# A change to a kernel

A Trainium2 kernel in Tile for eight cores. Each change is traced through the code before it is run; then its result is given, and at the end why.

## The inputs

From the reference program:

~~~python
D_MODEL = 2048
BATCH = 1
SEQ = 512
DEPTH = 1
GRID_W = 64
CTX_LEN = 256
MLA_HEADS = 8
MLA_NOPE = 128
MLA_ROPE = 64
MLA_QK_DIM = MLA_NOPE + MLA_ROPE
MLA_V = 128
MLA_Q_RANK = 512
MLA_KV_RANK = 256
NA_HEADS = 8
NA_HEAD_DIM = 128
NA_KH = 8
NA_KW = 16
MLA_OUT = MLA_HEADS * MLA_V
NA_WIDTH = NA_HEADS * NA_HEAD_DIM
MIX_WIDTH = MLA_OUT + NA_WIDTH
IN_MLA = MLA_Q_RANK + MLA_KV_RANK + MLA_ROPE
IN_WIDTH = IN_MLA + 3 * NA_WIDTH
N_EXPERTS = 16
EC_CAPACITY_FACTOR = 2
D_EXPERT = 1024
ROPE_THETA = 10000.0
EPS = 1e-6
Q_BLOCK = 128
N_MOD = 6
MLA_SCALE = MLA_QK_DIM ** -0.5
NA_SCALE = NA_HEAD_DIM ** -0.5
kernel_name = "hybrid_mla_natten_ec_moe_dit"
_drawn_inputs = setup_float32
def setup_float32(seed: int = 0) -> dict:
    key = jax.random.key(0)
    ks = jax.random.split(key, 32)
    f32 = jnp.float32
    D = D_MODEL
    def nrm(k, shape, scale):
        return jax.random.normal(k, shape, f32) * scale
    def gain(k, shape):
        return 1.0 + 0.02 * jax.random.normal(k, shape, f32)
    return {
        "x": nrm(ks[0], (BATCH, SEQ, D), 1.0),
        "c": nrm(ks[1], (BATCH, D), 1.0),
        "ctx": nrm(ks[2], (BATCH, CTX_LEN, D), 1.0),
        "c_ctx": nrm(ks[3], (D,), 1.0),
        "w_mod": nrm(ks[4], (DEPTH, D, N_MOD * D), 0.5 * D ** -0.5),
        "b_mod": nrm(ks[5], (DEPTH, N_MOD * D), 0.01),
        "g_norm1": gain(ks[6], (DEPTH, D)),
        "w_in": nrm(ks[7], (DEPTH, D, IN_WIDTH), D ** -0.5),
        "g_qa": gain(ks[8], (DEPTH, MLA_Q_RANK)),
        "w_qb": nrm(ks[9], (DEPTH, MLA_Q_RANK, MLA_HEADS * MLA_QK_DIM), MLA_Q_RANK ** -0.5),
        "g_kva": gain(ks[10], (DEPTH, MLA_KV_RANK)),
        "w_kvb": nrm(ks[11], (DEPTH, MLA_KV_RANK, MLA_HEADS * (MLA_NOPE + MLA_V)), MLA_KV_RANK ** -0.5),
        "g_q_mla": gain(ks[12], (DEPTH, MLA_QK_DIM)),
        "g_k_mla": gain(ks[13], (DEPTH, MLA_QK_DIM)),
        "g_q_na": gain(ks[14], (DEPTH, NA_HEAD_DIM)),
        "g_k_na": gain(ks[15], (DEPTH, NA_HEAD_DIM)),
        "rpb_na": nrm(ks[16], (DEPTH, NA_HEADS, 2 * NA_KH - 1, 2 * NA_KW - 1), 0.1),
        "g_out_mla": gain(ks[17], (DEPTH, MLA_OUT)),
        "g_out_na": gain(ks[18], (DEPTH, NA_WIDTH)),
        "w_out": nrm(ks[19], (DEPTH, MIX_WIDTH, D), MIX_WIDTH ** -0.5),
        "g_norm2": gain(ks[20], (DEPTH, D)),
        "w_router": nrm(ks[21], (DEPTH, D, N_EXPERTS), D ** -0.5),
        "w_gate": nrm(ks[22], (DEPTH, N_EXPERTS, D, D_EXPERT), D ** -0.5),
        "w_up": nrm(ks[23], (DEPTH, N_EXPERTS, D, D_EXPERT), D ** -0.5),
        "w_down": nrm(ks[24], (DEPTH, N_EXPERTS, D_EXPERT, D), D_EXPERT ** -0.5),
    }
def setup_float32(seed=0):
    import zlib
    import numpy as np
    out = dict(_drawn_inputs(seed))
    spreads = {}
    factors = {'b_mod': 3.359,
     'g_norm1': 8.0,
     'g_qa': 8.0,
     'g_kva': 8.0,
     'g_q_mla': 8.0,
     'g_k_mla': 8.0,
     'g_q_na': 8.0,
     'g_k_na': 8.0,
     'rpb_na': 8.0,
     'g_out_mla': 8.0,
     'g_out_na': 8.0,
     'g_norm2': 8.0}
    for name, (base, spread) in spreads.items():
        noise = np.random.default_rng([zlib.crc32(name.encode()), seed]).standard_normal(out[name].shape)
        drawn = base * np.exp(spread * noise) if base else spread * noise
        out[name] = __import__('jax').numpy.asarray(drawn.astype(out[name].dtype))
    for name, factor in factors.items():
        out[name] = (out[name] * factor).astype(out[name].dtype)
    return out
def setup_inputs():
    return {k: jnp.asarray(v).astype(jnp.bfloat16) for k, v in setup_float32(0).items()}
~~~

## The kernel

This version passes the check below. Parts that the changes do not touch are left out, as marked.

~~~python
import numpy as np
import ml_dtypes
import concourse.bass as bass
from concourse import mybir
BF = mybir.dt.bfloat16
H = mybir.dt.float16
F32 = mybir.dt.float32
A = mybir.AluOpType
AF = mybir.ActivationFunctionType
AX = mybir.AxisListType.X
EPS = 1e-6
ALL = ("core_a", "core_b", "hbm")
GRP = [list(range(8))]
def input_shard_spec():
    return {
        "w_qb": (None, None, ALL),
        "w_kvb": (None, None, ALL),
        "rpb_na": (None, ALL, None, None),
        "g_out_mla": (None, ALL),
        "g_out_na": (None, ALL),
        "w_out": (None, None, ALL),
        "g_norm2": (None, ALL),
# ... lines 23 to 26 left out
    }
def _tables():
    p = np.arange(128)
    inv = 10000.0 ** (-np.arange(16, dtype=np.float64) / 16)
# ... lines 31 to 35 left out
    ac = np.where(isrow, 0.0, c[None, :] * inv[f % 16][:, None])
    def ab(fn, sign):
        a = np.where(isrow, fn(ar) * sign, 0.0)
        b = np.where(isrow, 0.0, fn(ac) * sign)
        return np.concatenate([a, b], axis=1)
# ... lines 41 to 43 left out
    tq = np.where(quarter < 2, ab(np.cos, one), ab(np.sin, qs))
    tk1 = ab(np.cos, one)
    tk2 = ab(np.sin, np.where(quarter == 0, 1.0, -1.0))
# ... lines 47 to 49 left out
    col = 0
# ... lines 51 to 67 left out
class _Mem:
    SIZE = {BF: 2, H: 2, F32: 4}
    def __init__(self, pool, total):
        self.pool, self.holes, self.used = pool, [(0, total)], {}
    def alloc(self, shape, dt, name, top=False):
# ... lines 73 to 83 left out
        t = self.pool.tile(shape, dt, name=name, offset=off)
        self.used[t.tensor.name] = (off, off + n)
        return t
    def fits(self, n, spare=0):
        return any(b - a >= n for a, b in self.holes) and sum(b - a for a, b in self.holes) >= n + spare
    def free(self, *tiles):
        for t in tiles:
            self.holes.append(self.used.pop(t.tensor.name))
        self.holes.sort()
        out = []
        for a, b in self.holes:
            if out and out[-1][1] == a:
                out[-1] = (out[-1][0], b)
            else:
                out.append((a, b))
        self.holes = out
def kernel(tc, ins, outs):
    nc = tc.nc
    out = outs[0]
    rope_d, mask_d, selm_d = [nc.inline_tensor(a, name=n) for a, n in zip(_tables(), ("ropec", "maskc", "selmc"))]
    pid = nc.sync.partition_id()
    x, ctx, w_in, w_mod = ins["x"], ins["ctx"], ins["w_in"], ins["w_mod"]
    sync_dep = mybir.DependencyInfo(mybir.DependencyClass.Sync, mybir.DependencyReason.DATA)
    with tc.sbuf_pool(name="all", bufs=1, reuse_waits="tile") as G, tc.tile_pool(name="dram", bufs=1, space=bass.MemoryType.DRAM) as DR, tc.psum_pool(name="ps", bufs=1) as PS:
        mem = _Mem(G, 206 * 1024)
        gt, free = mem.alloc, mem.free
        def b1(dt=F32, n=512):
            return PS.tile([128, n], dt, name="b1", tag="b1", bufs=4)
        def b2(n=1024):
            return PS.tile([128, n], F32, name="b2", tag="b2", bufs=2)
        def after(ins_, dep):
            tc.add_manual_dep(ins_.ins, dep.ins.name, sync_dep, reason="order of the loads")
            return ins_
        line = []
        def queue(d):
            if len(line) >= 3:
                after(d, line[-3])
            line.append(d)
            return d
        every_mod = gt([128, 8, 8], F32, "every_mod")
        every_h = [gt([128, 8, 4, 96], H, f"every_h{q}") for q in range(4)]
        every_p = gt([128, 8, 768], H, "every_p")
        every_on = gt([128, 8, 260], F32, "every_on")
        every_om = gt([128, 8, 260], F32, "every_om")
# ... lines 128 to 134 left out
        nc.vector.memset(prmB[:], 0.0)
        bm = ins["b_mod"]
        nc.scalar.dma_start(out=prmA[0:16, :], in_=ins["c"][0, :].rearrange("(a b) -> a b", b=128))
        nc.scalar.dma_start(out=prmA[16:32, :], in_=ins["c_ctx"][:].rearrange("(a b) -> a b", b=128))
        nc.scalar.dma_start(out=prmA[36:52, :], in_=ins["g_norm1"][0, :].rearrange("(a b) -> a b", b=128))
        wq_s = gt([128, 4, 192], BF, "wq_s")
        wkv_s = gt([128, 2, 256], BF, "wkv_s")
        ropec = gt([128, 216], F32, "ropec_s")
        maskt = gt([128, 1280], BF, "maskt")
        nc.scalar.dma_start(out=wq_s[:], in_=ins["w_qb"][0].rearrange("(k p) c -> p k c", p=128))
        nc.scalar.dma_start(out=maskt[:], in_=mask_d[:, :])
        nc.scalar.dma_start(out=wkv_s[:], in_=ins["w_kvb"][0].rearrange("(k p) c -> p k c", p=128))
        nc.scalar.dma_start(out=ropec[:], in_=rope_d[:, :])
        xt = gt([96, 2048], BF, "xt")
        wm = [gt([128, 16, 256], BF, f"wm{ch}") for ch in range(2)]
        for ch in range(2):
            nc.sync.dma_start(out=prmA[32 + 2 * ch:34 + 2 * ch, :], in_=bm[0, bass.ds(pid * 256 + 2048 * ch, 256)].rearrange("(a b) -> a b", b=128))
        nc.sync.dma_start(out=xt[0:64, :], in_=x[0, bass.ds(pid * 64, 64), :])
        nc.sync.dma_start(out=xt[64:96, :], in_=ctx[0, bass.ds(pid * 32, 32), :])
        def load_mod(ch, t, k0, k1):
            return nc.sync.dma_start(out=t[:, k0:k1, :], in_=w_mod[0, 128 * k0:128 * k1, bass.ds(pid * 256 + 2048 * ch, 256)].rearrange("(k p) c -> p k c", p=128))
        for k in (0, 8):
            for ch in range(2):
                load_mod(ch, wm[ch], k, k + 8)
        wi = gt([128, 16, 512], BF, "wi")
        def load_wi(i):
            off = (0, 832, 832 + 1024, 832 + 2048)[i]
            return nc.sync.dma_start(out=wi[:, :, 128 * i:128 * i + 128], in_=w_in[0, :, bass.ds(pid * 128 + off, 128)].rearrange("(k p) c -> p k c", p=128))
# ... lines 163 to 173 left out
        padt = gt([15, 64], BF, "padt")
        nc.vector.memset(padt[:], 0.0)
        nc.sync.dma_start(out=padt[:, 16:47], in_=ins["rpb_na"][0, 0])
        padd = DR.tile([15, 64], BF, name="padd")
# ... lines 178 to 181 left out
        idh = gt([128, 128], H, "idh")
# ... lines 183 to 211 left out
        free(tid, tdx, tcol)
        def rsq(o, i, scale, eps, lbias, tmp):
            nc.scalar.activation(tmp, i, AF.Ln, bias=eps, scale=scale)
            nc.scalar.activation(o, tmp, AF.Exp, bias=lbias, scale=-0.5)
# ... lines 216 to 225 left out
        qa_c, kva_c = colB[:, 16:20], colB[:, 20:22]
        gqn, gkn, gqr, gkr, gqna, gkna, gom, gon = (colB[:, i:i + 1] for i in range(22, 30))
# ... lines 228 to 230 left out
        loaded = {}
        def prefetch(n, spare=0):
            for _ in range(n):
                if not pend or not mem.fits(8192, spare):
                    return
                nm, j, c = pend.pop(0)
                t = gt([128, 16, 256], BF, f"e_{nm}{j}{c}", top=True)
                if nm == "w_down":
                    v = t[:].rearrange("p k f -> p (k f)").rearrange("p (k f) -> p k f", k=8)
                    src = ins[nm][0, j, :, 512 * c:512 * c + 512].rearrange("(k p) f -> p k f", p=128)
                else:
                    v, src = t[:], ins[nm][0, j, :, 256 * c:256 * c + 256].rearrange("(k p) f -> p k f", p=128)
                n_ = v.shape[1] // 2
                for h_ in range(2):
                    queue(nc.sync.dma_start(out=v[:, n_ * h_:n_ * h_ + n_, :], in_=src[:, n_ * h_:n_ * h_ + n_, :]))
                loaded[nm, j, c] = (t, v)
        with tc.collective(replica_groups=GRP, shared_outs=[t[:] for t in shared], sems=len(shared)) as cc:
            sems = {t.tensor.name: s for t, s in zip(shared, cc.sems)}
            def bcast(dst, src, **kw):
                s = sems[dst.tensor.name]
                cc.remote_dma_broadcast_einops(dst[:], src, remote_sem=s, **kw)
                trig = cc.last_trigger
                cc.wait_inc(s, 16, acquire=[dst[:]])
                return trig
# ... lines 255 to 307 left out
            nc.vector.tensor_copy(colB[96:128, 24:26], colB[0:32, 24:26])
            free(prmB)
            def hl(k):
                return every_h[k // 4][:, :, k % 4, 0:64].rearrange("p r (b c) -> p b r c", c=16)
            def hc(k):
                return every_h[k // 4][:, :, k % 4, 64:96]
            bias3 = gt([128, 8, 48], BF, "bias3")
            pa = padd[:]
            for r in range(8):
                src = bass.AP(tensor=pa.tensor, offset=pa.offset + r * 64, ap=[[1, 16], [64, 8], [1, 48]])
                nc.sync.dma_start(out=bias3[16 * r:16 * r + 16, :, :], in_=src)
            pp, pk, pq = b2(768), b2(768), b1()
            def proj(dst, w0, k, with_ctx):
                nc.tensor.matmul(dst[:, 0:512].rearrange("p (b r c) -> p b r c", b=4, r=8), wi[:, k, w0:w0 + 128], hl(k), start=k == 0, stop=k == 15)
                if with_ctx:
                    nc.tensor.matmul(dst[:, 512:768].rearrange("p (r c) -> p r c", r=8), wi[:, k, w0:w0 + 128], hc(k), start=k == 0, stop=k == 15)
            for q in range(4):
                for k in range(4 * q, 4 * q + 4):
                    proj(pp, 0, k, True)
            p_own = gt([128, 768], H, "p_own")
            nc.vector.tensor_copy(p_own[:, 0:512], pp[:, 0:512])
            nc.scalar.copy(p_own[:, 512:768], pp[:, 512:768])
            t_p = bcast(every_p, p_own[:], repeat="R p f -> S p R f")
            wq = gt([128, 4, 256], H, "wq")
            wkv = gt([128, 2, 256], H, "wkv")
            for k in range(4):
                g = qa_c[:, k:k + 1]
                nc.vector.tensor_scalar(wq[:, k, 0:192], wq_s[:, k, :], g, None, A.mult)
                nc.vector.tensor_scalar(wq[:, k, 192:224], wq_s[:, k, 160:192], g, None, A.mult)
                nc.vector.tensor_scalar(wq[:, k, 224:256], wq_s[:, k, 128:160], g, None, A.mult)
            for k in range(2):
                nc.vector.tensor_scalar(wkv[:, k, :], wkv_s[:, k, :], kva_c[:, k:k + 1], None, A.mult)
            tq = gt([128, 512], F32, "tq")
            tk1 = gt([128, 512], F32, "tk1")
            tk2 = gt([128, 512], F32, "tk2")
            for i, (t, gcol) in enumerate(((tq, gqr), (tk1, gkr), (tk2, gkr))):
                o = 72 * i
                t4 = t[:].rearrange("p (b r c) -> p b r c", b=4, r=8)
                for b in range(4):
                    nc.vector.tensor_tensor(out=t4[:, b], in0=ropec[:, o:o + 8].unsqueeze(2).to_broadcast([128, 8, 16]), in1=ropec[:, o + 8 + 16 * b:o + 24 + 16 * b].unsqueeze(1).to_broadcast([128, 8, 16]), op=A.add)
                nc.vector.tensor_scalar(t[:], t[:], gcol, None, A.mult)
            gqk = gt([128, 1], F32, "gqk")
            nc.vector.tensor_tensor(out=gqk[:], in0=gqn, in1=gkn, op=A.mult)
            nab = gt([128, 1280], BF, "nab")
            col = 0
            for b in range(4):
                d0, d1 = (0 if b else 1), (3 if b < 3 else 2)
                n = (d1 - d0) * 128
                nc.vector.tensor_tensor(out=nab[:, col:col + n].rearrange("p (d r c) -> p d r c", r=8, c=16), in0=maskt[:, col:col + n].rearrange("p (d r c) -> p d r c", r=8, c=16), in1=bias3[:].rearrange("p r (d c) -> p d r c", c=16)[:, d0:d1], op=A.add)
                col += n
            free(wq_s, wkv_s, maskt, bias3, padt)
            def later_mod(chs):
                for ch in chs:
                    wm.append(gt([128, 16, 256], BF, f"wm{ch}"))
                    for k in (0, 8):
                        queue(after(load_mod(ch, wm[ch], k, k + 8), t_p))
            queue(after(load_wi(1), t_p))
            queue(after(load_wi(3), t_p))
            later_mod((2, 3))
            wo = gt([128, 16, 256], BF, "wo")
            wos = ins["w_out"][0].rearrange("(k p) c -> p k c", p=128)
            for k in (8, 0):
                queue(after(nc.sync.dma_start(out=wo[:, k:k + 8, :], in_=wos[:, k:k + 8, :]), t_p))
# ... lines 371 to 419 left out
            zku = gt([128, 768], F32, "zku")
            nc.vector.tensor_tensor(out=zku[:], in0=zk[:], in1=rkv[:], op=A.mult)
            sz = gt([128, 768], BF, "sz")
            nc.scalar.activation(sz[:], zku[:], AF.Square)
            ps1 = b2(768)
            for (u, v) in halves:
                nc.tensor.matmul(ps1[:, u:v], ones_b[0:64, :], spe[:, u:v], start=True, stop=False)
                nc.tensor.matmul(ps1[:, u:v], ones_b[:], sz[:, u:v], start=False, stop=True)
            qz = gt([128, 2, 512], F32, "qz")
            nc.vector.tensor_tensor(out=qz[:, 1, :], in0=zq[:, 512:1024], in1=tq[:], op=A.mult)
            nc.vector.tensor_scalar(qz[:, 0, :], zq[:, 0:512], gqk[:], None, A.mult)
            sq_ps = b1()
            nc.tensor.matmul(sq_ps[:], ones_b[:], szq[:, 0, :], start=True, stop=False)
            nc.tensor.matmul(sq_ps[:], ones_b[0:64, :], szq[0:64, 1, :], start=False, stop=True)
            scq = b1()
            for k in range(4):
                nc.tensor.matmul(scq[:], ones_b[:], sqp[:, k, :], start=k == 0, stop=k == 3)
            scq_s = gt([128, 512], F32, "scq_s")
            nc.scalar.activation(scq_s[:], scq[:], AF.Copy, scale=EPS * 192.0 / 512.0)
            nc.vector.tensor_tensor(out=scq_s[:], in0=scq_s[:], in1=sq_ps[:], op=A.add)
            rqm = gt([128, 512], F32, "rqm")
            rsq(rqm[:], scq_s[:], 1.0 / 192, eps2_c, ls192, lnq[:])
            rk_m = gt([128, 768], F32, "rk_m")
            rsq(rk_m[:], ps1[:], 1.0 / 192, eps_c, zero_c, lnt[:])
            qm = gt([128, 2, 512], H, "qm")
            km = gt([128, 2, 768], H, "km")
            kr = b2(768)
# ... lines 447 to 459 left out
            for t in range(6):
                for k in range(2):
                    nc.tensor.matmul(pvm[:, 128 * t:128 * t + 128], evp[:, 4 + k, 128 * t:128 * t + 128], wkv[:, k, 128:256], start=k == 0, stop=k == 1)
            vm = gt([128, 6, 128], H, "vm")
            nc.vector.tensor_tensor(out=vm[:], in0=pvm[:].rearrange("p (t d) -> p t d", t=6), in1=rv[:, 1, 0:6].unsqueeze(2).to_broadcast([128, 6, 128]), op=A.mult)
            for k in range(16):
                proj(pq, 128, k, False)
            vn = gt([128, 6, 128], H, "vn")
            qn_f = gt([128, 512], F32, "qn_f")
            nc.scalar.copy(qn_f[:], pq[:])
            pv = b2(768)
            for k in range(16):
                proj(pv, 384, k, True)
            vnT = gt([128, 768], H, "vnT")
            nc.scalar.copy(vnT[:], pv[:])
            tpv = b1(H, 1024)
            for t in range(6):
                nc.tensor.transpose(tpv[:, 128 * t:128 * t + 128], vnT[:, 128 * t:128 * t + 128], idh[:])
            nc.vector.tensor_copy(vn[:].rearrange("p t d -> p (t d)"), tpv[:, 0:768])
            free(vnT)
            nc.scalar.activation(sq[:, 0, 0:512], qn_f[:], AF.Square)
            qnT = gt([128, 512], H, "qnT")
            knT = gt([128, 768], H, "knT")
            rq = gt([128, 512], F32, "rq")
            rk = gt([128, 768], F32, "rk")
            ssq = b1()
            nc.tensor.matmul(ssq[:], ones_b[:], sq[:, 0, 0:512], start=True, stop=True)
            ssk = b2(768)
            for (u, v) in halves:
                nc.tensor.matmul(ssk[:, u:v], ones_b[:], sq[:, 1, u:v], start=True, stop=True)
            rsq(rq[:], ssq[:], 1.0 / 128, eps_c, ls128, lnt[:, 0:512])
            rsq(rk[:], ssk[:], 1.0 / 128, eps_c, zero_c, lnt[:])
            nc.vector.scalar_tensor_tensor(out=qnT[:], in0=qn_f[:], scalar=gqna, in1=rq[:], op0=A.mult, op1=A.mult)
            nc.vector.scalar_tensor_tensor(out=knT[:], in0=kn_f[:], scalar=gkna, in1=rk[:], op0=A.mult, op1=A.mult)
            free(wi, every_p, sqp, skv, spe, rkv, zku, rk_m, sz, kk, tk1, tk2, tq, wq, wkv, szq, scq_s, rqm, qz, lnq, rv, *every_h)
            later_mod((4, 5))
            scb = gt([128, 16, 64], H, "scb")
            nc.gpsimd.tensor_copy(scb[:], sc[:, 0:16].unsqueeze(2).to_broadcast([128, 16, 64]))
            def mod_late(pair, dsts):
                pb = b1(F32, 256)
                for h_, i in enumerate(pair):
                    nc.tensor.matmul(pb[64 * h_:64 * h_ + 64, :], ones_b[0:1, 0:64], rows[:, i, :], start=True, stop=False, skip_group_check=True)
                for k in range(16):
                    for h_, i in enumerate(pair):
                        nc.tensor.matmul(pb[64 * h_:64 * h_ + 64, :], scb[:, k, :], wm[2 + i][:, k, :], start=False, stop=k == 15, skip_group_check=True)
                for h_, (i, dst) in enumerate(zip(pair, dsts)):
                    src = pb[64 * h_:64 * h_ + 64, :]
                    if i == 2:
                        pg = b1(F32, 256)
                        nc.tensor.matmul(pg[:], ones_b[0:1, :], rows[:, 4, :], start=True, stop=True)
                        g2b = gt([128, 256], F32, "g2b")
                        nc.vector.tensor_copy(g2b[:], pg[:])
                        for o in range(2):
                            nc.vector.scalar_tensor_tensor(out=dst[64 * o:64 * o + 64, :], in0=src, scalar=1.0, in1=g2b[64 * h_:64 * h_ + 64, :], op0=A.add, op1=A.mult)
                        free(g2b)
                    else:
                        nc.vector.tensor_copy(dst[0:64, :], src)
                        nc.scalar.copy(dst[64:128, :], src)
            prefetch(30, 40000)
            st = gt([128, 8, 3], F32, "st")
            Pb = [gt([128, 768], H, f"P{i}") for i in range(3)]
            Pt = [gt([128, 768], H, f"Pt{i}") for i in range(3)]
            sob = gt([128, 512], BF, "so")
            turn = [0]
            def soft(i, S, P, n):
                nm, sm, ri = st[:, i, 0:1], st[:, i, 1:2], st[:, i, 2:3]
                nc.vector.tensor_reduce(out=nm, in_=S, axis=AX, op=A.max, negate=True)
                nc.scalar.activation(P[:, 0:n], S, AF.Exp, bias=nm, accum_out=sm)
                nc.vector.reciprocal(out=ri, in_=sm)
                nc.vector.tensor_scalar(P[:, 0:n], P[:, 0:n], ri, None, A.mult)
            def finish(oT, gcol, dstt, every):
                nc.scalar.activation(sob[:], oT[:], AF.Square)
                nc.vector.tensor_scalar(dstt[:, 0:256].bitcast(H), oT[:], gcol, None, A.mult)
                sp = b1(F32, 4)
                for b in range(4):
                    nc.tensor.matmul(sp[:, b:b + 1], sob[:, 128 * b:128 * b + 128], ones_b[:, 0:1], start=True, stop=True)
                nc.vector.tensor_copy(dstt[:, 256:260], sp[:])
                return bcast(every, dstt[:], repeat="R p f -> S p R f")
            def attend(i, S, l0, vals, oT, b):
                n = 768 - l0
                w = turn[0] % 3
                turn[0] += 1
                P, pts = Pb[w], Pt[w]
                soft(i, S[:, l0:768], P, n)
                nb = n // 128
                tp = b1(H, 1024)
                for j in range(nb):
                    nc.tensor.transpose(tp[:, 128 * j:128 * j + 128], P[:, 128 * j:128 * j + 128], idh[:])
                (nc.vector.tensor_copy if i % 2 else nc.scalar.copy)(pts[:, 0:n], tp[:, 0:n])
                for j in range(nb):
                    nc.tensor.matmul(oT[:, 128 * b:128 * b + 128], vals[j], pts[:, 128 * j:128 * j + 128], start=j == 0, stop=j == nb - 1)
            onT, omT = b1(), b1()
            on_s = gt([128, 260], F32, "on_s")
            om_s = gt([128, 260], F32, "om_s")
            col = 0
            for b in range(4):
                k0, k1 = max(b - 1, 0), min(b + 2, 4)
                n = (k1 - k0) * 128
                S = b2(768)
                l0 = 512 - n
                nc.tensor.matmul(S[:, l0:512], qnT[:, 128 * b:128 * b + 128], knT[:, 128 * k0:128 * k1], start=True, stop=False)
                nc.tensor.matmul(S[:, l0:512], flipb[:], nab[:, col:col + n], start=False, stop=True)
                nc.tensor.matmul(S[:, 512:768], qnT[:, 128 * b:128 * b + 128], knT[:, 512:768], start=True, stop=True)
                col += n
                attend(b, S, l0, [vn[:, kk_, :] for kk_ in list(range(k0, k1)) + [4, 5]], onT, b)
            t_on = finish(onT, gon, on_s, every_on)
            for b in range(4):
                S = b2(768)
                for (u, v) in halves:
                    for i in range(2):
                        nc.tensor.matmul(S[:, u:v], qm[:, i, 128 * b:128 * b + 128], km[:, i, u:v], start=i == 0, stop=i == 1)
                attend(4 + b, S, 0, [vm[:, j, :] for j in range(6)], omT, b)
            t_om = finish(omT, gom, om_s, every_om)
            mod_late((0, 2), (gate1, a2))
            mod_late((1, 3), (sh2, gate2))
            free(*wm[2:], scb, qnT, knT, vn, vm, qm, km, qn_f, kn_f, sq, rq, rk, lnt, nab, st, sob, *Pb, *Pt)
            prefetch(30, 34000)
            x1 = gt([128, 4, 256], F32, "x1")
            z = gt([128, 4, 256], H, "z")
# ... lines 579 to 591 left out
            for m in range(2):
                nc.tensor.transpose(tp2[:, 128 * m:128 * m + 128], sh2h[:, 128 * m:128 * m + 128], idh[:])
            nc.vector.tensor_copy(s2T[:].rearrange("p m t -> p (m t)"), tp2[:, 0:256])
            def inv(i, e):
                nc.vector.reduce_sum(out=rs[:, i, :], in_=e[:, :, 256:260].rearrange("p r b -> p b r"), axis=AX)
                rsq(rab[:, i, :], rs[:, i, :], 1.0 / 1024, eps_c, zero_c, rsl[:, i, :])
            def merge(i, e):
                res = []
                for b in range(4):
                    if b % 2 == 0:
                        p_ = b1()
                    o = p_[:, 256 * (b % 2):256 * (b % 2) + 256]
                    for k in range(8):
                        nc.tensor.matmul(o, e[:, k, 64 * b:64 * b + 64].bitcast(H), wo[:, 8 * i + k, :], start=k == 0, stop=k == 7)
                    res.append(o)
                return res
            inv(1, every_on)
            for b, pa in enumerate(merge(1, every_on)):
                nc.vector.scalar_tensor_tensor(out=tmp[:, b, :], in0=pa, scalar=rab[:, 1, b:b + 1], in1=gate1[:], op0=A.mult, op1=A.mult)
                nc.vector.tensor_tensor(out=tmp[:, b, :], in0=tmp[:, b, :], in1=x_own[:, b, :], op=A.add)
            inv(0, every_om)
            for b, pa in enumerate(merge(0, every_om)):
                nc.vector.scalar_tensor_tensor(out=x1[:, b, :], in0=pa, scalar=rab[:, 0, b:b + 1], in1=gate1[:], op0=A.mult, op1=A.mult)
                nc.vector.tensor_tensor(out=x1[:, b, :], in0=x1[:, b, :], in1=tmp[:, b, :], op=A.add)
                nc.vector.tensor_tensor(out=z[:, b, :], in0=x1[:, b, :], in1=a2[:], op=A.mult)
                nc.scalar.activation(x1q[:, b, :], x1[:, b, :], AF.Square, accum_out=lg[:, 64 + b:65 + b])
                tpz = b1(H, 1024)
                for m in range(2):
                    nc.tensor.transpose(tpz[:, 128 * m:128 * m + 128], z[:, b, 128 * m:128 * m + 128], idh[:])
                nc.scalar.copy(zT[:, :, 128 * b:128 * b + 128], tpz[:, 0:256].rearrange("p (m t) -> p m t", m=2))
            pl = b1(F32, 128)
            for b in range(4):
                for m in range(2):
# ... lines 625 to 667 left out
            for b in range(4):
                nc.gpsimd.tensor_scalar(h2f[:, b, :], z[:, b, :], r2[:, b:b + 1], None, A.mult)
                nc.gpsimd.tensor_tensor(out=h2[:, b, :], in0=h2f[:, b, :], in1=sh2[:], op=A.add)
            for b in range(4):
                nc.vector.tensor_tensor(out=Pm[:, b], in0=iotaE[:], in1=rank16[:, b, :].unsqueeze(1).to_broadcast([128, 64, 16]), op=A.is_equal)
            for m in range(2):
                for n in range(2):
                    px = b1()
                    for b in range(4):
                        nc.tensor.matmul(px[:], h2[:, b, 128 * m:128 * m + 128], Pm[:, b].rearrange("p s e -> p (s e)")[:, 512 * n:512 * n + 512], start=b == 0, stop=b == 3)
                    (nc.scalar.copy if n else nc.vector.tensor_copy)(xo[:, m, :].rearrange("p (e s) -> p s e", e=16)[:, 32 * n:32 * n + 32, :], px[:].rearrange("p (s e) -> p s e", e=16))
            t_x = bcast(xsT, xo[:], rearrange="R p m (S f) -> S p R m f")
            Po = gt([128, 4, 2, 64], F32, "Po")
            for b in range(4):
                nc.vector.tensor_tensor(out=Po[:, b], in0=iotaE[:, :, 0].unsqueeze(1).to_broadcast([128, 2, 64]), in1=rnk[:, b, :].unsqueeze(2).to_broadcast([128, 2, 64]), op=A.is_equal)
            pgs = b1(F32, 2)
            for b in range(4):
                nc.tensor.matmul(pgs[:], Po[:, b].rearrange("p j s -> p (j s)"), own[:, :, b], start=b == 0, stop=b == 3)
            gsl = gt([128, 1], F32, "gsl")
            for j in range(2):
                nc.vector.tensor_copy(gsl[64 * j:64 * j + 64, :], pgs[64 * j:64 * j + 64, j:j + 1])
            free(tot, lo, mx, own, ownt, rnk, junk, h2, h2f, xo, Po, thr, z, sh2, a2, gate1, x_own, selm, wr, rows, every_l, iotaE, flipb, ddh)
        Gm = gt([128, 8, 512], H, "Gm")
        y_all = gt([128, 8, 256], BF, "y_all")
        act = gt([128, 2, 8, 64], BF, "act")
        ysb = gt([128, 2048], BF, "ysb")
        fin = gt([128, 4, 256], BF, "fin")
        sgs = [gt([128, 2, 64], F32, f"sg{i}") for i in range(2)]
        prefetch(30)
        xk = xsT[:].rearrange("p r m f -> p (r m) f")
        for r in range(8):
            pg = b1(H, 1024)
            for b in range(4):
                for j in range(2):
                    nc.tensor.transpose(pg[64 * j:64 * j + 64, 128 * b:128 * b + 128], Pm[:, b, :, 2 * r + j], idh[:])
            (nc.scalar.copy if r % 2 else nc.vector.tensor_copy)(Gm[:, r, :], pg[:, 0:512])
        free(Pm)
        prefetch(30)
        for j in range(2):
            for c in range(4):
                ps = b1(F32, 256)
                pv4 = ps[:].rearrange("p (i t s) -> p i t s", i=2, t=2)
                for i, nm in enumerate(("w_gate", "w_up")):
                    w, wv = loaded[nm, j, c]
                    for t in range(2):
                        for k in range(16):
                            nc.tensor.matmul(pv4[:, i, t, :], wv[:, k, 128 * t:128 * t + 128], xk[:, k, 64 * j:64 * j + 64], start=k == 0, stop=k == 15)
                sg = sgs[c % 2]
                nc.scalar.activation(sg[:], pv4[:, 0], AF.Silu)
                nc.vector.tensor_tensor(out=act[:, j, 2 * c:2 * c + 2, :], in0=sg[:], in1=pv4[:, 1], op=A.mult)
                free(loaded["w_gate", j, c][0], loaded["w_up", j, c][0])
                prefetch(30, 18000)
        allf = [gt([128, 8, 256], BF, f"allf{b}") for b in range(4)]
        prefetch(30)
        with tc.collective(replica_groups=GRP, shared_outs=[t[:] for t in (y_all, *allf)], sems=5) as cc:
            py = [b2(), b2()]
            for c in range(4):
                o = py[c // 2][:, 512 * (c % 2):512 * (c % 2) + 512]
                for k in range(8):
                    for j in range(2):
                        nc.tensor.matmul(o[64 * j:64 * j + 64, :], act[:, j, k, :], loaded["w_down", j, c][1][:, k, :], start=k == 0, stop=k == 7, skip_group_check=True)
                nc.vector.tensor_scalar(ysb[:, 512 * c:512 * c + 512], o, gsl[:], None, A.mult)
            cc.remote_dma_broadcast_einops(y_all[:], ysb[:], remote_sem=cc.sems[0], rearrange="R p (S f) -> S p R f")
            cc.wait_inc(cc.sems[0], 16, acquire=[y_all[:]])
            for b in range(4):
                po = b1(F32, 256)
                for r in range(8):
                    nc.tensor.matmul(po[:], Gm[:, r, 128 * b:128 * b + 128], y_all[:, r, :], start=r == 0, stop=r == 7)
                nc.vector.tensor_tensor(out=po[:], in0=po[:], in1=gate2[:], op=A.mult)
                nc.vector.tensor_tensor(out=fin[:, b, :], in0=po[:], in1=x1[:, b, :], op=A.add)
                cc.remote_dma_broadcast_einops(allf[b][:], fin[:, b, :], remote_sem=cc.sems[1 + b], repeat="R p f -> S p R f")
                cc.wait_inc(cc.sems[1 + b], 16, acquire=[allf[b][:]])
            for b in range(4):
                (nc.sync if b % 2 else nc.scalar).dma_start(out=out[0].rearrange("(r b c) d -> b r c d", r=8, b=4)[b], in_=allf[b][:].rearrange("p s f -> p (s f)"))
~~~

## The check

Each version is built for the chip and then run in the instruction-level simulator with its race detector on. The run must end, and the outputs must be finite and agree with the reference within bounds. A version can fail by a data race, a semaphore race, a deadlock, NaN or inf, wrong values, a read of memory that it has not written, or a refusal by the build. The simulator fills memory that was never written with NaN and refuses most reads of bytes that still belong to an earlier tile. Tile gives a tile its slot at its first write; tiles of one tag take their slots in the order in which the code first writes them, while other ready work may be reordered; a deadlock over slots is found when the kernel is built.

## Change 1, to the kernel above

~~~diff
--- before.py
+++ after.py
@@ -108,7 +108,9 @@
         mem = _Mem(G, 206 * 1024)
         gt, free = mem.alloc, mem.free
         def b1(dt=F32, n=512):
-            return PS.tile([128, n], dt, name="b1", tag="b1", bufs=4)
+            return PS.tile([128, n], dt, name="b1", tag="b1", bufs=2)
+        def bl(dt=F32, n=512):
+            return PS.tile([128, n], dt, name="bl", tag="bl", bufs=2)
         def b2(n=1024):
             return PS.tile([128, n], F32, name="b2", tag="b2", bufs=2)
         def after(ins_, dep):
@@ -142,9 +144,9 @@
         ropec = gt([128, 216], F32, "ropec_s")
         maskt = gt([128, 1280], BF, "maskt")
         nc.scalar.dma_start(out=wq_s[:], in_=ins["w_qb"][0].rearrange("(k p) c -> p k c", p=128))
-        nc.scalar.dma_start(out=maskt[:], in_=mask_d[:, :])
-        nc.scalar.dma_start(out=wkv_s[:], in_=ins["w_kvb"][0].rearrange("(k p) c -> p k c", p=128))
-        nc.scalar.dma_start(out=ropec[:], in_=rope_d[:, :])
+        nc.gpsimd.dma_start(out=maskt[:], in_=mask_d[:, :])
+        nc.gpsimd.dma_start(out=wkv_s[:], in_=ins["w_kvb"][0].rearrange("(k p) c -> p k c", p=128))
+        nc.gpsimd.dma_start(out=ropec[:], in_=rope_d[:, :])
         xt = gt([96, 2048], BF, "xt")
         wm = [gt([128, 16, 256], BF, f"wm{ch}") for ch in range(2)]
         for ch in range(2):
@@ -316,7 +318,7 @@
             for r in range(8):
                 src = bass.AP(tensor=pa.tensor, offset=pa.offset + r * 64, ap=[[1, 16], [64, 8], [1, 48]])
                 nc.sync.dma_start(out=bias3[16 * r:16 * r + 16, :, :], in_=src)
-            pp, pk, pq = b2(768), b2(768), b1()
+            pp, pk, pq = b2(768), b2(768), bl()
             def proj(dst, w0, k, with_ctx):
                 nc.tensor.matmul(dst[:, 0:512].rearrange("p (b r c) -> p b r c", b=4, r=8), wi[:, k, w0:w0 + 128], hl(k), start=k == 0, stop=k == 15)
                 if with_ctx:
@@ -325,37 +327,38 @@
                 for k in range(4 * q, 4 * q + 4):
                     proj(pp, 0, k, True)
             p_own = gt([128, 768], H, "p_own")
-            nc.vector.tensor_copy(p_own[:, 0:512], pp[:, 0:512])
+            p_cp = nc.vector.tensor_copy(p_own[:, 0:512], pp[:, 0:512])
             nc.scalar.copy(p_own[:, 512:768], pp[:, 512:768])
             t_p = bcast(every_p, p_own[:], repeat="R p f -> S p R f")
-            wq = gt([128, 4, 256], H, "wq")
-            wkv = gt([128, 2, 256], H, "wkv")
-            for k in range(4):
-                g = qa_c[:, k:k + 1]
-                nc.vector.tensor_scalar(wq[:, k, 0:192], wq_s[:, k, :], g, None, A.mult)
-                nc.vector.tensor_scalar(wq[:, k, 192:224], wq_s[:, k, 160:192], g, None, A.mult)
-                nc.vector.tensor_scalar(wq[:, k, 224:256], wq_s[:, k, 128:160], g, None, A.mult)
-            for k in range(2):
-                nc.vector.tensor_scalar(wkv[:, k, :], wkv_s[:, k, :], kva_c[:, k:k + 1], None, A.mult)
-            tq = gt([128, 512], F32, "tq")
-            tk1 = gt([128, 512], F32, "tk1")
-            tk2 = gt([128, 512], F32, "tk2")
-            for i, (t, gcol) in enumerate(((tq, gqr), (tk1, gkr), (tk2, gkr))):
-                o = 72 * i
-                t4 = t[:].rearrange("p (b r c) -> p b r c", b=4, r=8)
+            with tc.issue_after(p_cp.ins):
+                wq = gt([128, 4, 256], H, "wq")
+                wkv = gt([128, 2, 256], H, "wkv")
+                for k in range(4):
+                    g = qa_c[:, k:k + 1]
+                    nc.vector.tensor_scalar(wq[:, k, 0:192], wq_s[:, k, :], g, None, A.mult)
+                    nc.vector.tensor_scalar(wq[:, k, 192:224], wq_s[:, k, 160:192], g, None, A.mult)
+                    nc.vector.tensor_scalar(wq[:, k, 224:256], wq_s[:, k, 128:160], g, None, A.mult)
+                for k in range(2):
+                    nc.vector.tensor_scalar(wkv[:, k, :], wkv_s[:, k, :], kva_c[:, k:k + 1], None, A.mult)
+                tq = gt([128, 512], F32, "tq")
+                tk1 = gt([128, 512], F32, "tk1")
+                tk2 = gt([128, 512], F32, "tk2")
+                for i, (t, gcol) in enumerate(((tq, gqr), (tk1, gkr), (tk2, gkr))):
+                    o = 72 * i
+                    t4 = t[:].rearrange("p (b r c) -> p b r c", b=4, r=8)
+                    for b in range(4):
+                        nc.vector.tensor_tensor(out=t4[:, b], in0=ropec[:, o:o + 8].unsqueeze(2).to_broadcast([128, 8, 16]), in1=ropec[:, o + 8 + 16 * b:o + 24 + 16 * b].unsqueeze(1).to_broadcast([128, 8, 16]), op=A.add)
+                    nc.vector.tensor_scalar(t[:], t[:], gcol, None, A.mult)
+                gqk = gt([128, 1], F32, "gqk")
+                nc.vector.tensor_tensor(out=gqk[:], in0=gqn, in1=gkn, op=A.mult)
+                nab = gt([128, 1280], BF, "nab")
+                col = 0
                 for b in range(4):
-                    nc.vector.tensor_tensor(out=t4[:, b], in0=ropec[:, o:o + 8].unsqueeze(2).to_broadcast([128, 8, 16]), in1=ropec[:, o + 8 + 16 * b:o + 24 + 16 * b].unsqueeze(1).to_broadcast([128, 8, 16]), op=A.add)
-                nc.vector.tensor_scalar(t[:], t[:], gcol, None, A.mult)
-            gqk = gt([128, 1], F32, "gqk")
-            nc.vector.tensor_tensor(out=gqk[:], in0=gqn, in1=gkn, op=A.mult)
-            nab = gt([128, 1280], BF, "nab")
-            col = 0
-            for b in range(4):
-                d0, d1 = (0 if b else 1), (3 if b < 3 else 2)
-                n = (d1 - d0) * 128
-                nc.vector.tensor_tensor(out=nab[:, col:col + n].rearrange("p (d r c) -> p d r c", r=8, c=16), in0=maskt[:, col:col + n].rearrange("p (d r c) -> p d r c", r=8, c=16), in1=bias3[:].rearrange("p r (d c) -> p d r c", c=16)[:, d0:d1], op=A.add)
-                col += n
-            free(wq_s, wkv_s, maskt, bias3, padt)
+                    d0, d1 = (0 if b else 1), (3 if b < 3 else 2)
+                    n = (d1 - d0) * 128
+                    nc.vector.tensor_tensor(out=nab[:, col:col + n].rearrange("p (d r c) -> p d r c", r=8, c=16), in0=maskt[:, col:col + n].rearrange("p (d r c) -> p d r c", r=8, c=16), in1=bias3[:].rearrange("p r (d c) -> p d r c", c=16)[:, d0:d1], op=A.add)
+                    col += n
+                free(wq_s, wkv_s, maskt, bias3, padt)
             def later_mod(chs):
                 for ch in chs:
                     wm.append(gt([128, 16, 256], BF, f"wm{ch}"))
@@ -428,10 +431,10 @@
             qz = gt([128, 2, 512], F32, "qz")
             nc.vector.tensor_tensor(out=qz[:, 1, :], in0=zq[:, 512:1024], in1=tq[:], op=A.mult)
             nc.vector.tensor_scalar(qz[:, 0, :], zq[:, 0:512], gqk[:], None, A.mult)
-            sq_ps = b1()
+            sq_ps = bl()
             nc.tensor.matmul(sq_ps[:], ones_b[:], szq[:, 0, :], start=True, stop=False)
             nc.tensor.matmul(sq_ps[:], ones_b[0:64, :], szq[0:64, 1, :], start=False, stop=True)
-            scq = b1()
+            scq = bl()
             for k in range(4):
                 nc.tensor.matmul(scq[:], ones_b[:], sqp[:, k, :], start=k == 0, stop=k == 3)
             scq_s = gt([128, 512], F32, "scq_s")
@@ -467,17 +470,6 @@
             vn = gt([128, 6, 128], H, "vn")
             qn_f = gt([128, 512], F32, "qn_f")
             nc.scalar.copy(qn_f[:], pq[:])
-            pv = b2(768)
-            for k in range(16):
-                proj(pv, 384, k, True)
-            vnT = gt([128, 768], H, "vnT")
-            nc.scalar.copy(vnT[:], pv[:])
-            tpv = b1(H, 1024)
-            for t in range(6):
-                nc.tensor.transpose(tpv[:, 128 * t:128 * t + 128], vnT[:, 128 * t:128 * t + 128], idh[:])
-            nc.vector.tensor_copy(vn[:].rearrange("p t d -> p (t d)"), tpv[:, 0:768])
-            free(vnT)
-            nc.scalar.activation(sq[:, 0, 0:512], qn_f[:], AF.Square)
             qnT = gt([128, 512], H, "qnT")
             knT = gt([128, 768], H, "knT")
             rq = gt([128, 512], F32, "rq")
@@ -491,8 +483,6 @@
             rsq(rk[:], ssk[:], 1.0 / 128, eps_c, zero_c, lnt[:])
             nc.vector.scalar_tensor_tensor(out=qnT[:], in0=qn_f[:], scalar=gqna, in1=rq[:], op0=A.mult, op1=A.mult)
             nc.vector.scalar_tensor_tensor(out=knT[:], in0=kn_f[:], scalar=gkna, in1=rk[:], op0=A.mult, op1=A.mult)
-            free(wi, every_p, sqp, skv, spe, rkv, zku, rk_m, sz, kk, tk1, tk2, tq, wq, wkv, szq, scq_s, rqm, qz, lnq, rv, *every_h)
-            later_mod((4, 5))
             scb = gt([128, 16, 64], H, "scb")
             nc.gpsimd.tensor_copy(scb[:], sc[:, 0:16].unsqueeze(2).to_broadcast([128, 16, 64]))
             def mod_late(pair, dsts):
@@ -515,7 +505,9 @@
                     else:
                         nc.vector.tensor_copy(dst[0:64, :], src)
                         nc.scalar.copy(dst[64:128, :], src)
-            prefetch(30, 40000)
+            free(every_p, sqp, skv, spe, rkv, zku, rk_m, sz, kk, tk1, tk2, tq, wq, wkv, szq, scq_s, rqm, qz, lnq, rv)
+            later_mod((4, 5))
+            prefetch(30, 22000)
             st = gt([128, 8, 3], F32, "st")
             Pb = [gt([128, 768], H, f"P{i}") for i in range(3)]
             Pt = [gt([128, 768], H, f"Pt{i}") for i in range(3)]
@@ -548,10 +540,31 @@
                 (nc.vector.tensor_copy if i % 2 else nc.scalar.copy)(pts[:, 0:n], tp[:, 0:n])
                 for j in range(nb):
                     nc.tensor.matmul(oT[:, 128 * b:128 * b + 128], vals[j], pts[:, 128 * j:128 * j + 128], start=j == 0, stop=j == nb - 1)
-            onT, omT = b1(), b1()
+            omT = bl()
             on_s = gt([128, 260], F32, "on_s")
             om_s = gt([128, 260], F32, "om_s")
             col = 0
+            for b in range(4):
+                S = b2(768)
+                for (u, v) in halves:
+                    for i in range(2):
+                        nc.tensor.matmul(S[:, u:v], qm[:, i, 128 * b:128 * b + 128], km[:, i, u:v], start=i == 0, stop=i == 1)
+                attend(4 + b, S, 0, [vm[:, j, :] for j in range(6)], omT, b)
+            t_om = finish(omT, gom, om_s, every_om)
+            vnT = gt([128, 768], H, "vnT")
+            for u, v, f in ((0, 512, hl), (512, 768, hc)):
+                pv = bl(F32, v - u)
+                for k in range(16):
+                    o = pv[:].rearrange("p (b r c) -> p b r c", b=4, r=8) if u == 0 else pv[:].rearrange("p (r c) -> p r c", r=8)
+                    nc.tensor.matmul(o, wi[:, k, 384:512], f(k), start=k == 0, stop=k == 15)
+                nc.scalar.copy(vnT[:, u:v], pv[:])
+            tpv = b1(H, 1024)
+            for t in range(6):
+                nc.tensor.transpose(tpv[:, 128 * t:128 * t + 128], vnT[:, 128 * t:128 * t + 128], idh[:])
+            nc.vector.tensor_copy(vn[:].rearrange("p t d -> p (t d)"), tpv[:, 0:768])
+            free(vnT, wi, *every_h)
+            prefetch(30, 24000)
+            onT = bl()
             for b in range(4):
                 k0, k1 = max(b - 1, 0), min(b + 2, 4)
                 n = (k1 - k0) * 128
@@ -563,13 +576,6 @@
                 col += n
                 attend(b, S, l0, [vn[:, kk_, :] for kk_ in list(range(k0, k1)) + [4, 5]], onT, b)
             t_on = finish(onT, gon, on_s, every_on)
-            for b in range(4):
-                S = b2(768)
-                for (u, v) in halves:
-                    for i in range(2):
-                        nc.tensor.matmul(S[:, u:v], qm[:, i, 128 * b:128 * b + 128], km[:, i, u:v], start=i == 0, stop=i == 1)
-                attend(4 + b, S, 0, [vm[:, j, :] for j in range(6)], omT, b)
-            t_om = finish(omT, gom, om_s, every_om)
             mod_late((0, 2), (gate1, a2))
             mod_late((1, 3), (sh2, gate2))
             free(*wm[2:], scb, qnT, knT, vn, vm, qm, km, qn_f, kn_f, sq, rq, rk, lnt, nab, st, sob, *Pb, *Pt)
@@ -599,7 +605,7 @@
                 res = []
                 for b in range(4):
                     if b % 2 == 0:
-                        p_ = b1()
+                        p_ = (b1, bl)[i]()
                     o = p_[:, 256 * (b % 2):256 * (b % 2) + 256]
                     for k in range(8):
                         nc.tensor.matmul(o, e[:, k, 64 * b:64 * b + 64].bitcast(H), wo[:, 8 * i + k, :], start=k == 0, stop=k == 7)
@@ -615,7 +621,7 @@
                 nc.vector.tensor_tensor(out=x1[:, b, :], in0=x1[:, b, :], in1=tmp[:, b, :], op=A.add)
                 nc.vector.tensor_tensor(out=z[:, b, :], in0=x1[:, b, :], in1=a2[:], op=A.mult)
                 nc.scalar.activation(x1q[:, b, :], x1[:, b, :], AF.Square, accum_out=lg[:, 64 + b:65 + b])
-                tpz = b1(H, 1024)
+                tpz = b2()[:, 0:512].bitcast(H)
                 for m in range(2):
                     nc.tensor.transpose(tpz[:, 128 * m:128 * m + 128], z[:, b, 128 * m:128 * m + 128], idh[:])
                 nc.scalar.copy(zT[:, :, 128 * b:128 * b + 128], tpz[:, 0:256].rearrange("p (m t) -> p m t", m=2))
@@ -672,7 +678,7 @@
                 nc.vector.tensor_tensor(out=Pm[:, b], in0=iotaE[:], in1=rank16[:, b, :].unsqueeze(1).to_broadcast([128, 64, 16]), op=A.is_equal)
             for m in range(2):
                 for n in range(2):
-                    px = b1()
+                    px = (b1, bl)[n]()
                     for b in range(4):
                         nc.tensor.matmul(px[:], h2[:, b, 128 * m:128 * m + 128], Pm[:, b].rearrange("p s e -> p (s e)")[:, 512 * n:512 * n + 512], start=b == 0, stop=b == 3)
                     (nc.scalar.copy if n else nc.vector.tensor_copy)(xo[:, m, :].rearrange("p (e s) -> p s e", e=16)[:, 32 * n:32 * n + 32, :], px[:].rearrange("p (s e) -> p s e", e=16))
@@ -696,7 +702,7 @@
         prefetch(30)
         xk = xsT[:].rearrange("p r m f -> p (r m) f")
         for r in range(8):
-            pg = b1(H, 1024)
+            pg = (b1, bl)[r % 2](H, 1024)
             for b in range(4):
                 for j in range(2):
                     nc.tensor.transpose(pg[64 * j:64 * j + 64, 128 * b:128 * b + 128], Pm[:, b, :, 2 * r + j], idh[:])
@@ -705,7 +711,7 @@
         prefetch(30)
         for j in range(2):
             for c in range(4):
-                ps = b1(F32, 256)
+                ps = (b1, bl)[c % 2](F32, 256)
                 pv4 = ps[:].rearrange("p (i t s) -> p i t s", i=2, t=2)
                 for i, nm in enumerate(("w_gate", "w_up")):
                     w, wv = loaded[nm, j, c]
@@ -730,7 +736,7 @@
             cc.remote_dma_broadcast_einops(y_all[:], ysb[:], remote_sem=cc.sems[0], rearrange="R p (S f) -> S p R f")
             cc.wait_inc(cc.sems[0], 16, acquire=[y_all[:]])
             for b in range(4):
-                po = b1(F32, 256)
+                po = (b1, bl)[b % 2](F32, 256)
                 for r in range(8):
                     nc.tensor.matmul(po[:], Gm[:, r, 128 * b:128 * b + 128], y_all[:, r, :], start=r == 0, stop=r == 7)
                 nc.vector.tensor_tensor(out=po[:], in0=po[:], in1=gate2[:], op=A.mult)
~~~

### Trace

1. Hunks in order.
- `b1` falls from 4 slots to 2. A new tag `bl` has 2 slots, and `b2` stays at 2 slots of two banks.
- The loads of `maskt`, `wkv_s` and `ropec` move from scalar to gpsimd.
- `pq` becomes `bl()`.
- The `wq`/`wkv`/`tq`/`nab` block goes under `tc.issue_after(p_cp.ins)`.
- `sq_ps` and `scq` become `bl()`.
- A block after `nc.scalar.copy(qn_f[:], pq[:])` is removed: `pv`, `vnT`, `tpv`, the `vn` copy, `free(vnT)` and one Square into `sq[:, 0, 0:512]`.
- The big `free` and `later_mod((4, 5))` move down, without `wi` and `every_h`; the spare goes to 22000.
- The MLA attention loop goes before the `vn` work, which returns with `bl` tiles; the NA loop follows. `onT` and `omT` are `bl`.
- `merge` uses `(b1, bl)[i]`, `tpz` is a `b2` slice, and `px`, `pg`, `ps`, `po` alternate between tags.

2. PSUM total. `b1` has 2 slots of one bank, `bl` 2 slots of one bank, `b2` 2 slots of 1024 fp32, which is 2 banks each. The sum is 2 + 2 + 4 = 8 banks, and the Trainium skill gives 8 banks of 2 KiB per partition. It fits exactly.

3. DMA issuers. The three loads keep their source and destination; only the queue changes. They are plain loads into SBUF, and a DMA issued from GpSimd may do that (even with a cast). The readers are the `nab`, `wkv`, `tq`, `tk1` and `tk2` vector instructions, whose accesses Tile tracks whatever the queue. The dtype of `mask_d` comes from `_tables`, left out, but GpSimd DMA would tolerate a cast too. This closes.

4. Does `issue_after` make a cycle? `p_cp` is the vector copy out of `pp`; it waits for the 16 trips of `proj(pp, 0, k, True)`. The block holds only vector instructions that read loads, `colB` columns and `ropec`. No matmul into `pp` reads `wq`, `tq` or `nab`, so nothing before `p_cp` depends on the block. The edge points forward only.

5. Do the `bl` slots deadlock in the middle part? Tiles take slots at first write. The printed first writes run: `sq_ps` (slot 0), `scq` (slot 1), then `pq` at `proj(pq, 128, k, False)`. `sq_ps` is last read by the add into `scq_s` and `scq` by the `AF.Copy`, both before `pq` is written in code, and neither needs `pq`. `pq` ends with the copy to `qn_f`. Then `omT`, `pv` (512), `pv` (256), `onT`. At the second `pv` the holders are `omT`, released by `finish(omT, ...)`, which is earlier in code, and the first `pv`, released by its copy. `onT` waits on released tiles too. No cycle.

6. `b1` with two slots. In `attend`, `tp` lives until the copy to `pts`; `finish` holds one `sp`. In `mod_late((0, 2), ...)`, `pb` is live while `pg` is written: two tiles, two slots. `pg` ends with the copy to `g2b`, and `pb` with the last vector instruction. `ssq` is one tile. In `merge(0, ...)` trips b=0 and b=2 take both `b1` slots before any reader; inside the consuming loop the old `tpz` would have asked for a third, but it is `b2()` now. `merge(1, ...)` holds two `bl` tiles in the same way. `pl = b1(F32, 128)` comes after these are consumed. The `b1` uses in the left-out lines (around 371 to 419, for instance) cannot be counted.

7. `tpz = b2()[:, 0:512].bitcast(H)`: 512 fp32 are 1024 fp16, 2 KiB, one bank. Transposes go to columns 0 to 255 in unit step and even length, and the dtype matches fp16 `z`. Legal.

8. The moved `vn` work. First trip: `pv` is [128, 512], viewed `b=4, r=8`, c=16, against `hl(k)` of p, 4, 8, 16; `start` at k=0 and `stop` at k=15. Second: `pv` [128, 256], r=8, c=32, against `hc(k)`. The weights `wi[:, k, 384:512]` are those that `proj(pv, 384, ...)` used. `wi` and `every_h` are no longer in the earlier `free`; they are released in `free(vnT, wi, *every_h)` after the last trip. `vn` is written by the copy from `tpv` before the NA loop takes `vn[:, kk_, :]`. This part is sound.

9. The early MLA loop reads `qm`, `km`, `vm`. `vm` is written above from `pvm`; `qm` and `km` are allocated above, and their writers lie in 447 to 459, before this point in both versions. `every_om` and `every_on` have separate semaphores through `sems[dst.tensor.name]`, so swapping the two broadcasts mixes no count.

10. The removed block held six things. `pv`, `vnT`, `tpv`, the `vn` copy and the free reappear lower. The sixth is
`nc.scalar.activation(sq[:, 0, 0:512], qn_f[:], AF.Square)`.
Does it reappear? The added lines contain no `AF.Square` at all. The squares left in the printed text write `sz`, `sob` and `x1q`. So `qn_f` is written by the copy and no printed instruction squares it.

11. Who reads those bytes? Still there, unchanged:
`nc.tensor.matmul(ssq[:], ones_b[:], sq[:, 0, 0:512], start=True, stop=True)`,
then `rsq(rq[:], ssq[:], ...)` and `qnT` = `qn_f` times `gqna` times `rq`. `sq` plane 1 is read by `ssk` over `halves` and pairs with `kn_f`; its writer is in left-out lines. Plane 0 columns 0 to 511 had its printed writer in the deleted line. Could a left-out line write plane 0 too? That cannot be excluded by print, yet the other squares there have their own tiles (`sqp`, `skv`, `spe`, `szq`), and `sq` looks like the NA pair: index 0 for q, 1 for k.

12. What happens at the read? `sq` comes from `gt` at an explicit offset in the pool `all`. With no write to plane 0, its bytes are either untouched (NaN fill) or the leftovers of a freed tile at that offset; the simulator refuses the second kind and has nothing valid for the first. All 512 columns on 128 partitions are affected, on every core and every schedule, because no writer exists to be ordered.

13. Space. `wi` is 16384 bytes and `every_h` is 4 × 6144 = 24576 bytes per partition, held longer. After the prefetch with spare 22000, the new tiles are `st` 96, `Pb` 4608, `Pt` 4608, `sob` 1024, `on_s` and `om_s` 2080, `vnT` 1536, `g2b` 1024: about 15 KB, under 22000, fragmentation aside. Whether `later_mod((4, 5))`, two tiles of 8192, finds holes depends on unseen allocations; the freed list includes `every_p` at 12288, `qz` 4096 and many more. No printed line shows a refusal.

14. Ranking. Slots, banks, semaphore counts and moved operands close. The one certain fault is the lost Square: `sq[:, 0, 0:512]` is consumed by the `ssq` matmul without a printed write. It should be met in simulation as a read of unwritten or another tile's bytes, before any NaN reaches an output. If a hidden line does write plane 0, wrong values in the NA branch would follow instead. The forecast is a failed check by an uninitialised read.

Verdict before the run: it reads memory that it has not written, or goes out of bounds (chance of passing: 4 in 100).

### Result

The version read memory that it had not written, or went out of bounds.

~~~text
concourse.bass_interp.WorkerFailure: Worker process crashed during simulation: 1 (exit code 1), 2 (exit code 1), 3 (exit code 1), 4 (exit code 1), 5 (exit code 1), 6 (exit code 1), 7 (exit code 1), 8 (exit code 1)
Worker 1 raised RuntimeError: Attempt to read data for sbuf tensor sq_504 (id: 74) accessed memory that's potentially conflicting with
- wm1_132 (line 84, id: 25)
(The other workers' errors are in this exception's `raised`, and on stderr.)
~~~

## Trying a fix

Steps 10 to 12 found this fault: the deleted Square was the printed writer of sq[:, 0, 0:512]. The message's sq_504 is sq, and wm1_132 is wm1, whose earlier bytes the ssq matmul still meets there. A repair restores that Square after the copy into qn_f and before ssq.

~~~diff
--- before.py
+++ after.py
@@ -471,4 +471,5 @@
             qn_f = gt([128, 512], F32, "qn_f")
             nc.scalar.copy(qn_f[:], pq[:])
+            nc.scalar.activation(sq[:, 0, 0:512], qn_f[:], AF.Square)
             qnT = gt([128, 512], H, "qnT")
             knT = gt([128, 768], H, "knT")
~~~

The Square writes all 512 columns of plane 0 that ssq reads, so the plane holds valid data and rq gets its sum of squares. It takes no PSUM slot and no new SBUF. What may still show is hidden behind the first fault: a data race, wrong values, or another read of an earlier tile's bytes further on. These look bearable, so a pass is more likely than not. Chance of passing: 77 in 100.

The patched version passed the check.

The pass confirms that the missing Square was the fault, and that slots and space hold in this version; it was not run on a chip. The patch cures the fault: it puts back the one write that `ssq` reads and keeps every other hunk, so it gives nothing up. The forecast's doubts about the spares and the two `b1` slots did not come true. The moved parts were run only together.

## Why change 1 failed

The rule is the check's: the simulator refuses most reads of bytes that still belong to an earlier tile, and the `ssq` matmul's read is one of them. `gt` places tiles at offsets that freed tiles used, so a tile's allocation alone does not make its bytes its own. Before the change the Square wrote plane 0 ahead of the `ssq` matmul.

A chip would be harmed as well, by the code alone: `ssq` would sum leftover bytes instead of squares, and `rq` and `qnT` would be wrong. Not run.

The trace in hindsight. The forecast was right, by the right cause. Steps 10 to 12 decided it: the deleted block was listed item by item, the Square was found missing from the added lines, and its remaining reader was quoted.

Step 11 left open whether a left-out line writes plane 0; the refusal, with a one-line repair, settles that none wrote all of it. Step 12 left open NaN fill or an old tile; the message names an old tile. Steps 5, 6 and 13 rested partly on left-out slot uses and on unseen `alloc` totals; the patched version, which differs from the failing one by that one line, passed, so neither slots nor space fail.

To carry over. When a block is removed and rewritten elsewhere, match every deleted instruction to its new place, and for each one that is missing find who still reads its output. A line that serves a different tensor from its neighbours, such as the Q square inside the V block here, is the one easily lost.
